# A change to a kernel

A Trainium2 kernel in raw Bass. Each change is traced through the code before it is run; then its result is given, and at the end why.

## The inputs

From the reference program:

~~~python
D_MODEL = 1024
BATCH = 1
SEQ = 1024
DEPTH = 1
CTX_LEN = 256
GRID_W = 64
D_MIX = D_MODEL
GLA_WIDTH = D_MIX // 2
CONV_WIDTH = D_MIX // 4
POOL_WIDTH = D_MIX - GLA_WIDTH - CONV_WIDTH
GLA_HEADS = 4
GLA_DV = GLA_WIDTH // GLA_HEADS
GLA_DK = GLA_DV // 2
GLA_KEY_WIDTH = GLA_HEADS * GLA_DK
GATE_RANK = 16
GATE_TAU = 16.0
CHUNK = 64
CONV_K = 3
CONV_HEADS = 4
POOL_WINDOWS = (2, 4, 8, 16)
POOL_GROUP = POOL_WIDTH // len(POOL_WINDOWS)
D_FF = 4 * D_MODEL
N_MOD = 6
EPS = 1e-6
Q_OFF = 0
K_OFF = Q_OFF + GLA_KEY_WIDTH
V_OFF = K_OFF + GLA_KEY_WIDTH
G_OFF = V_OFF + GLA_WIDTH
R_OFF = G_OFF + 2 * GATE_RANK
CB_OFF = R_OFF + GLA_WIDTH
CC_OFF = CB_OFF + CONV_WIDTH
CH_OFF = CC_OFF + CONV_WIDTH
P_OFF = CH_OFF + CONV_WIDTH
IN_COLS = P_OFF + POOL_WIDTH
kernel_name = 'hybrid_gla_conv_pool_dit_trunk'
_drawn_inputs = setup_inputs
def setup_inputs(seed: int = 0) -> dict:
    key = jax.random.key(seed)
    ks = jax.random.split(key, 20)
    f32 = jnp.float32
    nrm = lambda k, shape, s: jax.random.normal(k, shape, f32) * s
    return {
        'x': nrm(ks[0], (BATCH, SEQ, D_MODEL), 1.0),
        'c': nrm(ks[1], (BATCH, D_MODEL), 1.0),
        'ctx': nrm(ks[2], (BATCH, CTX_LEN, D_MODEL), 1.0),
        'c_ctx': nrm(ks[3], (D_MODEL,), 1.0),
        'w_mod': nrm(ks[4], (DEPTH, D_MODEL, N_MOD * D_MODEL), 0.5 * D_MODEL ** -0.5),
        'b_mod': nrm(ks[5], (DEPTH, N_MOD * D_MODEL), 0.02),
        'norm1_w': 1.0 + nrm(ks[6], (DEPTH, D_MODEL), 0.02),
        'norm2_w': 1.0 + nrm(ks[7], (DEPTH, D_MODEL), 0.02),
        'w_in': nrm(ks[8], (DEPTH, D_MODEL, IN_COLS), D_MODEL ** -0.5),
        'gla_gate_w': nrm(ks[9], (DEPTH, 2, GATE_RANK, GLA_KEY_WIDTH), GATE_RANK ** -0.5),
        'gla_gate_b': jax.random.uniform(ks[10], (DEPTH, 2, GLA_KEY_WIDTH), f32, 1.0, 5.0),
        'gla_norm_w': 1.0 + nrm(ks[11], (DEPTH, GLA_DV), 0.02),
        'conv_w': nrm(ks[12], (DEPTH, CONV_K, CONV_WIDTH), CONV_K ** -0.5),
        'pool_w': nrm(ks[13], (DEPTH, len(POOL_WINDOWS), POOL_GROUP, POOL_GROUP), POOL_GROUP ** -0.5),
        'pool_scale': 1.0 + nrm(ks[14], (DEPTH, POOL_WIDTH), 0.02),
        'w_out': nrm(ks[15], (DEPTH, D_MIX, D_MODEL), D_MIX ** -0.5),
        'w_mlp1': nrm(ks[16], (DEPTH, D_MODEL, D_FF), D_MODEL ** -0.5),
        'w_mlp2': nrm(ks[17], (DEPTH, D_FF, D_MODEL), D_FF ** -0.5),
        'final_norm_w': 1.0 + nrm(ks[18], (D_MODEL,), 0.02),
    }
def setup_inputs(seed=0):
    import zlib
    import numpy as np
    out = dict(_drawn_inputs(seed))
    spreads = {}
    factors = {'norm1_w': 6.302,
     'norm2_w': 41.263,
     'gla_gate_w': 2.749,
     'gla_norm_w': 64.0,
     'pool_scale': 64.0,
     'final_norm_w': 8.427,
     'ctx': 5.58,
     'c_ctx': 8.0,
     'gla_gate_b': 3.481}
    for name, (base, spread) in spreads.items():
        noise = np.random.default_rng([zlib.crc32(name.encode()), seed]).standard_normal(out[name].shape)
        drawn = base * np.exp(spread * noise) if base else spread * noise
        out[name] = __import__('jax').numpy.asarray(drawn.astype(out[name].dtype))
    for name, factor in factors.items():
        out[name] = (out[name] * factor).astype(out[name].dtype)
    return out
~~~

## The kernel

This version passes the check below. Parts that the changes do not touch are left out, as marked.

~~~python
from contextlib import ExitStack
import concourse.bass as bass
from concourse import mybir
F32 = mybir.dt.float32
F32R = mybir.dt.float32r
U8 = mybir.dt.uint8
U32 = mybir.dt.uint32
ALU = mybir.AluOpType
ACT = mybir.ActivationFunctionType
P = 128
D = 1024
KT = D // P
N = 1024
NC = 256
NA = N + NC
HALF = 512
HEADS, DK, DV = 4, 64, 128
CH = 64
# ... lines 19 to 23 left out
WINDOWS = (2, 4, 8, 16)
RANK = 16
# ... lines 26 to 28 left out
CK = D
KIB = 1024
# ... lines 31 to 45 left out
ACC_A, ACC_C, ACC_B = range(3)
PARTS = ((ACC_A, 0, 0, True), (ACC_C, 1, 1, True), (ACC_A, 0, 1, False), (ACC_C, 0, 1, False),
# ... lines 48 to 103 left out
for _g, _q in enumerate((36, 68)):
    put(_q // 8, _q % 8, "md", _g)
for _jobs in PLAN.values():
    _jobs.sort(key=lambda job: (job[0] != "O"))
# ... lines 108 to 124 stand in the diff
S_OF = {job: s for s, job in enumerate(SMALL)}
COLS = {}
_at = 0
for _name, _w in (("cc", 2 * KT), ("bmod", 6 * KT), ("n1", KT), ("n2", KT), ("fw", KT), ("gb", 4),
                  ("gnw", 1), ("cw", 6), ("ps", 2), ("eps", 1), ("one", 1),
                  ("ident", P), ("ones", P), ("inv", 2 * SEG), ("maskf", P), ("maskb", P), ("pw", 2 * P)):
    COLS[_name] = (_at, _at + _w)
    _at += _w
NSMALL = _at
NFIRST = COLS["inv"][0]
def hybrid_trunk(nc, wstream, wg_in, wm1, wm2, xt, ct, small_in, gw_in, out):
    ctx = ExitStack()
    with ctx:
        cursor = [(nc.sbuf_base + 63) // 64 * 64]
        def at(name, shape, dt, offset):
            return nc.alloc_sbuf_tensor_at(name, shape, dt, offset=offset)
# ... lines 141 to 146 left out
        raw = at("raw", [P, 2, KT, P], F32, raw_at)
        w_hi = at("w_hi", [P, 2, KT, P], F32R, w_hi_at)
        w_lo = at("w_lo", [P, 2, KT, P], F32R, w_lo_at)
# ... lines 150 to 156 stand in the diff
        shift_dif = at("shift_dif", [P, KP], F32, GAIN2)
        SMALL_AT = area(NSMALL * 4)
        small = at("small", [P, NSMALL], F32, SMALL_AT)
        def col(name, rows=P):
            a, b = COLS[name]
            return small[0:rows, a:b]
        def one_col(name, i, rows=slice(0, P)):
            return small[rows, COLS[name][0] + i:COLS[name][0] + i + 1]
        ident, ones = col("ident"), col("ones")
        silu_c = at("silu_c", [P, 2 * KT], F32, area(64))
        AB1 = area(KT * 16)
        ab1 = at("ab1", [P, KT, 4], F32, AB1)
# ... lines 169 to 185 left out
        ZB = area(16 * KIB)
# ... lines 187 to 190 left out
        ZT = area(16 * KIB)
        ZF = cursor[0]
        assert nc.sbuf_usable_end - ZF >= 18 * KIB, nc.sbuf_usable_end - ZF
        assert len({place % LINE for place in (raw_at, w_hi_at, w_lo_at, HA, STATE, EARLY, ZB)}) == 1
        xs = at("xs", [P, KT, NA], F32, ZB)
# ... lines 196 to 202 stand in the diff
        c_hi = at("c_hi", [P, KT, NC], F32R, ZT)
        c_lo = at("c_lo", [P, KT, NC], F32R, ZT + 8 * KIB)
# ... lines 205 to 274 left out
        main = ctx.enter_context(nc.psum_tensor("main", [P, 2, N], F32))
        ob = ctx.enter_context(nc.psum_tensor("ob", [P, N], F32))
        sm = ctx.enter_context(nc.psum_tensor("sm", [P, 2, HALF], F32))
        def sem(name):
            return ctx.enter_context(nc.semaphore(name))
        small_in_done = sem("small_loaded")
        masks_loaded = sem("masks_loaded")
        gw_loaded = sem("gw_loaded")
        gw_rounded = sem("gw_rounded")
# ... lines 284 to 291 stand in the diff
        x2_loaded = [sem("x2_loaded0"), sem("x2_loaded1")]
        out_stored = sem("out_stored")
# ... lines 294 to 296 left out
        hi_made = sem("hi_made")
        split_done = sem("split_done")
        tile_done = sem("tile_done")
        main_free = [sem("main_free0"), sem("main_free1")]
        ctx_free = [sem("ctx_free0"), sem("ctx_free1")]
        small_done = sem("small_done")
        small_free = [sem("small_free0"), sem("small_free1")]
        c_exp = sem("c_exp")
# ... lines 305 to 316 stand in the diff
        gate_log = sem("gate_log")
        gate_dif = sem("gate_dif")
# ... lines 319 to 409 left out
        def small_freed(s):
            return small_free[s % 2], s // 2 + 1
# ... lines 412 to 442 left out
        def h_set(j):
            if j in SUM_AT:
                return h_sum[j][:, 0, :, :], h_sum[j][:, 1, :, :]
            half, ks = {0: (0, slice(0, KP)), 5: (0, slice(KP, KT)), 3: (1, slice(KP, KT))}[j]
            return h_hi[half][:, ks, :], h_lo[half][:, ks, :]
        def hid_bank(acc, odd):
# ... lines 449 to 457 stand in the diff
        def product_bank(s, acc, q):
            return bank(((2, 0, 4), (6, 4, 0))[s][acc] + q)
# ... lines 460 to 464 left out
        block = ctx.enter_context(nc.Block())
        @block.sync
# ... lines 467 to 473 stand in the diff
                sp.dma_start(raw[:, t % 2, :, :].rearrange("p k c -> p (k c)"), wstream[t]).then_inc(raw_loaded[t % 2], 16)
            def load_mod(n):
                if n >= 2:
                    sp.wait_ge(mod_taken, n - 1)
# ... lines 478 to 495 stand in the diff
            loads += [(KT * (t - 3) + 3, 1, load_tile, t) for t in range(4, T_OUT + 2)]
            for _, _, load, n in sorted(loads, key=lambda x: (x[0], x[1], x[3])):
                load(n)
            sp.wait_ge(o_done, 2 * HEADS)
            sp.dma_start(X[:, 0:4, :], xt[0:4].rearrange("k p n -> p k n")).then_inc(x2_loaded[0], 16)
# ... lines 501 to 610 left out
            for n, half in enumerate((1, 0)):
                cols = slice(half * HALF, (half + 1) * HALF)
# ... lines 613 to 620 left out
        def _(pool):
            link = chain(pool, pool_chain)
            pool.memset(silu_wide[:, :, :], 0.0).then_inc(wide_cleared, 1)
            pool.wait_ge(small_in_done, 16)
# ... lines 625 to 627 left out
            hi, lo = wg_parts[:, :, 0:2 * RANK], wg_parts[:, :, 2 * RANK:4 * RANK]
            link(pool.tensor_scalar(hi, wg[:, :, :], 1.0, None, ALU.mult))
            pool.tensor_tensor(lo, wg[:, :, :], hi.bitcast(F32), ALU.subtract).then_inc(wg_split, 1)
            def split(b, n, linked):
                pool.tensor_tensor(w_hi[:, b, :, :], raw[:, b, :, :], ones.unsqueeze(1).broadcast_to([P, KT, P]),
                                   ALU.mult).then_inc(linked, 1)
# ... lines 634 to 639 stand in the diff
                for i in (2, 3):
                    pool.wait_ge(*small_freed(S_OF[("u", h, i)]))
                for q in range(NCH - 1):
# ... lines 643 to 648 left out
                    pool.tensor_tensor(tst[DK:P, h % 2, c - 1, :], tst[DK:P, h % 2, c - 1, :], scaled_state[DK:P, :],
                                       ALU.add).then_inc(states_backward, 1)
# ... lines 651 to 739 left out
            for n, half in enumerate((1, 0)):
                cols = slice(half * HALF, (half + 1) * HALF)
# ... lines 742 to 745 left out
        def _(pe):
# ... lines 747 to 775 left out
            def squares_summed(acc_made, nth, s_out, half):
                pe.wait_ge(acc_made, KT + half)
                cols = slice(half * HALF, (half + 1) * HALF)
                pe.matmul(sm[:, half, :], ones, acc2[:, cols], start=True, stop=False)
                pe.wait_ge(sq_last, 2 * nth + half + 1)
                pe.matmul(sm[:, half, :], ones, sq2[:, cols], start=False, stop=True).then_inc(s_out, 1)
            def context_product(m, w_h, w_l, rows):
                for k in range(KT):
                    for w, x, begin, end in ((w_h, c_hi, k == 0, False), (w_h, c_lo, False, False),
                                             (w_l, c_hi, False, k == KT - 1)):
                        ins = pe.matmul(ob[0:rows, (m % 2) * HALF:(m % 2) * HALF + NC], w(k), x[:, k, :],
                                        start=begin, stop=end)
                return ins
            def modulation_rows(j):
# ... lines 790 to 799 stand in the diff
                s = S_OF[("turn", j)]
# ... lines 801 to 813 stand in the diff
            def sums_of(squares, halves, with_context, first, last):
                for half in halves:
                    ins = pe.matmul(main[:, 1, half * HALF:(half + 1) * HALF], ones, squares[:, half * HALF:(half + 1) * HALF],
                                    start=first, stop=last)
# ... lines 818 to 836 stand in the diff
                return s % 2
            def v_to_tokens(h, i):
# ... lines 839 to 844 left out
                ins.then_inc(small_done, 1)
# ... lines 846 to 869 left out
            def updates(h, n):
# ... lines 871 to 876 left out
                for q in range(4):
                    for r, b in enumerate(banks):
                        rows, c = slice(r * CH, (r + 1) * CH), chunks_of(n + r)[q]
# ... lines 880 to 883 left out
            def scores(h, i, d):
# ... lines 885 to 888 left out
                for q in range(4):
                    t = slice((4 * i + q) * P, (4 * i + q + 1) * P)
                    for e, b in enumerate(banks):
                        rows = slice(e * DK, (e + 1) * DK)
# ... lines 893 to 923 left out
            def mod_product(g):
# ... lines 925 to 928 left out
                ins.then_inc(small_done, 1)
            jobs = {"vt": v_to_tokens, "kt": k_to_tokens, "kc": kc_to_tokens, "cs": context_state, "u": updates,
                    "A": scores, "O": outputs, "ns": head_sums, "pl": pool_product, "md": mod_product}
            def gate_products(j):
# ... lines 933 to 940 left out
                pe.matmul(ob[:, (m % 2) * HALF:(m % 2) * HALF + NC], gw_parts[:, j, :], zsb[:, N:NA], start=True, stop=True)
                for half in range(2):
# ... lines 943 to 994 stand in the diff
                m = M_OF[name]
                pe.wait_ge(split_done, t + 1)
                if m <= M_OF["K1"]:
                    pe.wait_ge(*ctx_freed(m - 2))
                    context_product(m, lambda k: w_hi[:, t % 2, k, :], lambda k: w_lo[:, t % 2, k, :], P)
# ... lines 1000 to 1079 left out
            def hidden_products(i, odd, nth=3):
                for n, j in enumerate(HID_ORDER):
                    acc = PARTS[j][0]
# ... lines 1083 to 1100 left out
                    parts = h_set(j)
# ... lines 1102 to 1152 left out
            def last_sums(n, half):
                cols = slice(half * HALF, (half + 1) * HALF)
# ... lines 1155 to 1168 left out
        def _(act):
# ... lines 1170 to 1180 left out
            act.wait_ge(small_in_done, 16)
            act.activation(csig[:, :], col("cc"), ACT.Exp, scale=-1.0).then_inc(c_exp, 1)
            act.wait_ge(ctx_loaded, 16)
            def copy_rows(j):
                s = S_OF[("rows", j)]
# ... lines 1186 to 1198 stand in the diff
            log1(slice(HALF, N), main[:, 1, HALF:N])
            log1(slice(N, NA), ob[:, HALF:HALF + NC])
            act.wait_ge(rs1_made, 2)
            act.activation(rs1[:, HALF:NA], rs1[:, HALF:NA], ACT.Exp, scale=-0.5).then_inc(rs1_made, 1)
            act.wait_ge(sums1_done, 2)
            log1(slice(0, HALF), main[:, 1, 0:HALF])
            act.wait_ge(rs1_made, 4)
            act.activation(rs1[:, 0:HALF], rs1[:, 0:HALF], ACT.Exp, scale=-0.5).then_inc(rs1_made, 1)
            def weight_high(t):
                act.wait_ge(raw_loaded[t % 2], 16 * (t // 2 + 1))
                if t >= 2:
                    act.wait_ge(tile_done, stream_free(t - 2))
# ... lines 1211 to 1237 stand in the diff
                    act.activation(gw_parts[96:128, :, :], gw[96:128, :, :], ACT.Copy)
                    act.activation(gw_hi[64:96, :, :], gw[64:96, :, :], ACT.Copy).then_inc(gw_rounded, 1)
            def v_to_tokens(h, i):
                s = S_OF[("vt", h, i)]
                act.wait_ge(small_done, s + 1)
                if i < 2:
                    act.activation(vtok[:, 4 * i:4 * i + 4, h * DV:(h + 1) * DV],
                                   sm[:, s % 2, :].rearrange("p (t e) -> p t e", t=4), ACT.Copy).then_inc(small_free[s % 2], 1)
                else:
                    act.activation(vct0[:, h * DV:(h + 1) * DV], sm[:, s % 2, 0:DV], ACT.Copy)
                    act.activation(vct1[:, h * DV:(h + 1) * DV], sm[:, s % 2, DV:2 * DV], ACT.Copy).then_inc(small_free[s % 2], 1)
# ... lines 1249 to 1284 left out
            def outputs(h, i):
                if i == 1:
# ... lines 1287 to 1290 left out
                    act.activation(sqo[:, :], ob[:, :], ACT.Square).then_inc(sqo_made, 1)
            def head_sums(h, i):
                s = S_OF[("ns", h, i)]
                act.wait_ge(small_done, s + 1)
                half = slice(i * HALF, (i + 1) * HALF)
                rsqrt(rso[:, half], sm[:, s % 2, :], DV, rso_made, small_freed(s))
            def pool_product(i, half):
                s = S_OF[("pl", i, half)]
                act.wait_ge(small_done, s + 1)
                act.activation(ypool[:, i, half * HALF:(half + 1) * HALF], sm[:, s % 2, :], ACT.Copy,
                               scale=one_col("ps", i)).then_inc(small_free[s % 2], 1)
            jobs = {"vt": v_to_tokens, "kt": k_to_tokens, "kc": kc_to_tokens, "cs": context_state, "u": updates,
                    "mx": decay_states, "O": outputs,
# ... lines 1304 to 1310 stand in the diff
                act.activation(zsb[64:96, :], zsb[0:32, :].bitcast(F32), ACT.Copy).then_inc(z_copied, 1)
            def after_v(h, m):
                if h >= 1:
                    act.wait_ge(small_done, S_OF[("vt", h - 1, 2)] + 1)
                act.activation(vtmp[:, N:NA], ob[:, (m % 2) * HALF:(m % 2) * HALF + NC], ACT.Copy).then_inc(ctx_free[m % 2], 1)
                act.activation(vtmp[:, 0:N], main[:, m % 2, :], ACT.Copy).then_inc(main_free[m % 2], 1)
            def gates(j):
                m = M_OF[f"g{j}"]
                act.wait_ge(gate_min, j + 1)
                act.activation(t2[:, 0:N], main[:, m % 2, :], ACT.Abs, bias=one_col("gb", j)).then_inc(main_free[m % 2], 1)
                act.activation(t2[:, N:NA], ob[:, (m % 2) * HALF:(m % 2) * HALF + NC], ACT.Abs,
                               bias=one_col("gb", j)).then_inc(ctx_free[m % 2], 1)
# ... lines 1323 to 1389 left out
            def residual_squares(m0, acc_made, sq_made, nth, sums_done, rs_made, before, between, after):
                def square(i, b):
# ... lines 1392 to 1395 left out
                    if nth == 0:
                        act.activation(xg[:, :, bass.ds(i * 2 + b, 1), :],
                                       X[:, bass.ds(i * 2 + b, 1), :].rearrange("p k (h c) -> p h k c", h=2), ACT.Copy,
                                       scale=gain2[:, bass.ds(i * 2 + b, 1)]).then_inc(xg_made, 1)
# ... lines 1400 to 1402 left out
                def square_half(k, half, s_out):
                    cols = slice(half * HALF, (half + 1) * HALF)
                    act.activation(sq2[:, cols], X[:, k, cols], ACT.Square).then_inc(s_out, 1)
                def scale_half(k, half):
                    if nth == 0:
                        cols = slice(half * HALF, (half + 1) * HALF)
# ... lines 1409 to 1640 left out
            def scale_out(n, half):
                cols = slice(half * HALF, (half + 1) * HALF)
# ... lines 1643 to 1645 left out
            def last_rsqrt(n, half):
                act.wait_ge(sums3_done, n + 1)
                dst = rs2[:, half * HALF:(half + 1) * HALF]
                act.activation(dst, bank(2 + n), ACT.Ln, bias=col("eps"), scale=1.0 / D).then_inc(rs3_log, 1)
                act.wait_ge(rs3_log, n + 1)
                act.activation(bank(4 + n), dst, ACT.Exp, scale=-0.5).then_inc(rs3_made, 1)
                act.activation(dst, dst, ACT.Exp, scale=-0.5).then_inc(rs3_copied, 1)
# ... lines 1653 to 1659 left out
            scale_out(1, 0)
        @block.vector
# ... lines 1662 to 1667 stand in the diff
            tt(silu_c[:, :], csig[:, :], col("cc"), ALU.mult)
            dve.wait_ge(wide_cleared, 1)
            tt(silu_wide[:, :, 0:2], csig[:, :].rearrange("p (k v) -> p k v", v=2),
               col("cc").rearrange("p (k v) -> p k v", v=2), ALU.mult)
# ... lines 1672 to 1748 stand in the diff
            weight_low(1)
            dve.wait_ge(tile_done, 1)
            dve.tensor_copy(zsb[96:128, 0:N], main[32:64, 0, :])
            dve.tensor_copy(zsb[96:128, N:NA], ob[32:64, 0:NC])
            dve.wait_ge(z_copied, 1)
            tt(zsb[32:64, 0:N], main[0:32, 0, :], zsb[0:32, 0:N].bitcast(F32), ALU.subtract).then_inc(main_free[0], 1)
            tt(zsb[32:64, N:NA], ob[0:32, 0:NC], zsb[0:32, N:NA].bitcast(F32), ALU.subtract).then_inc(ctx_free[0], 1)
            def chain_states(h, part):
                if part == 0:
                    for i in (2, 3):
                        dve.wait_ge(*small_freed(S_OF[("u", h, i)]))
# ... lines 1760 to 1842 left out
            def after_p(i, m):
# ... lines 1844 to 1852 left out
                for r in range(2):
                    rows, w = slice(64 * r, 64 * r + 64), WINDOWS[2 * i + r]
# ... lines 1855 to 2062 left out
            def add_out(i, odd, n, acc, at, row, half):
                dve.wait_ge(hid_prod, i * NPART + (at + 1 - 2 * NPART))
                dve.wait_ge(y_copied, i * 3 + (-3 if n == 1 else -5 if n == 0 else -4))
                y = hid_block(odd, row, half)
                tt(y, y, hid_bank(acc, odd), ALU.add).then_inc(y_added, 1)
# ... lines 2068 to 2104 left out
            t_low(0, 0, 6)
            sum_low(3)
            w1_low(2, 5, 0)
# ... lines 2108 to 2118 stand in the diff
            t_low(1, 1, 4)
            t_low(1, 1, 6)
            third_out(2, 0)
# ... lines 2122 to 2162 left out
            def read(c, s, j, pairs=(0, 1)):
                acc, row, half, _ = PARTS[j]
                cols = slice(half * HALF, (half + 1) * HALF)
# ... lines 2166 to 2228 left out
            def scale_out(n, half, blocks):
                cols = slice(half * HALF, (half + 1) * HALF)
# ... lines 2231 to 2258 left out
    at = {}
# ... lines 2260 to 2263 left out
        at[name] = start
# ... lines 2265 to 2267 left out
        cols = slice(c * CK, (c + 1) * CK)
# ... lines 2269 to 2271 left out
    wm1 = w_mod[:, :2 * D].reshape(KT, P, 2, KT // 2, 2, P).transpose(3, 1, 0, 4, 2, 5).reshape(KT // 2, P, 4 * KT * P)
# ... lines 2273 to 2284 left out
    parts = {
        "cc": np.stack([by_feature(a["c"][0]), by_feature(a["c_ctx"])], axis=2),
        "bmod": by_feature(a["b_mod"][0]), "n1": by_feature(a["norm1_w"][0]), "n2": by_feature(a["norm2_w"][0]),
        "fw": by_feature(a["final_norm_w"]), "gb": a["gla_gate_b"][0].reshape(2, HEADS, DK).transpose(0, 2, 1).reshape(P, HEADS),
        "gnw": by_feature(a["gla_norm_w"][0]),
        "cw": a["conv_w"][0].reshape(3, 2, P).transpose(2, 1, 0),
# ... lines 2291 to 2296 left out
    small = np.zeros((P, NSMALL), np.float32)
    for name, (lo, hi) in COLS.items():
# ... lines 2299 to 2314 left out
~~~

## The check

Each version is built for the chip and then run in the instruction-level simulator with its race detector on. The run must end, and the outputs must be finite and agree with the reference within bounds. A version can fail by a data race, a semaphore race, a deadlock, NaN or inf, wrong values, a read of memory that it has not written, or a refusal by the build. The simulator fills memory that was never written with NaN and refuses most reads of bytes that still belong to an earlier tile.

## Change 1, to the kernel above

~~~diff
--- before.py
+++ after.py
@@ -108,17 +108,14 @@
 MIX_ORDER = [0, 1, 6, 7, 4, 2, 3, 5]
 GROUPS = 4
 ROWS = 32 * GROUPS
-SHIFTED_FIRST = 3
-FILL = (18, 2)
-SQ_ADDED = (1, 2, 3, 5, 6)
-COPY_AT = {0: 1, 2: 2, 4: 3}
+FILL = (9, 1)
 LOW_AT = 3
 H_ORDER = (4, 5, 6, 7, 0, 1, 2, 3)
 OUT_DVE = (6, 6)
 OUT_POOL = tuple(KT - _n for _n in OUT_DVE)
 OUT_ORDER = ((0, 1, 2, 6, 3, 7, 4, 5), (0, 1, 2, 3, 6, 4, 7, 5))
 BANKED = ("vt", "kt", "kc", "cs", "u", "A", "ns", "pl", "md")
-SMALL = [(_name, _j) for _j in range(KT // 2) for _name in ("rows", "turn")]
+SMALL = [(_name, _j) for _j in range(KT) for _name in ("rows", "turn")]
 for _t in range(NPROJ):
     for _s in range(KT):
         SMALL += [job for job in PLAN.get((_t, _s), ()) if job[0] in BANKED]
@@ -150,7 +147,7 @@
         HA = area(64 * KIB)
         a_hi = at("a_hi", [P, KT, N], F32R, HA)
         a_lo = at("a_lo", [P, KT, N], F32R, HA + 32 * KIB)
-        wmod = [at(f"wmod{j}", [P, KT, HALF], F32, HA + place * KIB) for j, place in enumerate((0, 32, 16, 48))]
+        wmod = [at(f"wmod{j}", [P, KT, 2 * P], F32, HA + (j % 2 * 32 + j // 2 * 8) * KIB) for j in range(KT)]
         mods = at("mods", [P, 4, KT], F32, area(KT * 16))
         GAIN2 = area(KT * 4)
         gain2 = at("gain2", [P, KT], F32, GAIN2)
@@ -196,7 +193,7 @@
         sq1 = at("sq1", [P, 2, NA], F32, ZA + 8 * KIB)
         acc1 = at("acc1", [P, NA], F32, ZA + 28 * KIB)
         rs1 = at("rs1", [P, NA], F32, ZF)
-        mrow = at("mrow", [ROWS, 2, HALF], F32, ZF + 5 * KIB)
+        mrow = at("mrow", [ROWS, 2, 2 * P], F32, ZF + 5 * KIB)
         silu_wide = at("silu_wide", [P, KT, 32], F32, ZE + 9 * KIB)
         fold = at("fold", [P, 2], F32, ZE + 10 * KIB)
         acc1b = at("acc1b", [P, NA], F32, ZA + 18 * KIB)
@@ -284,8 +281,7 @@
         gw_split = sem("gw_split")
         z_copied = sem("z_copied")
         wg_loaded = sem("wg_loaded")
-        wmod_loaded = [sem(f"wmod_loaded{j}") for j in range(KT // 2)]
-        x_loaded = [sem(f"x_loaded{k}") for k in range(KT)]
+        x_wmod_loaded = [sem(f"x_wmod_loaded{k}") for k in range(KT)]
         ctx_loaded = sem("ctx_loaded")
         raw_loaded = [sem("raw_loaded0"), sem("raw_loaded1")]
         mbuf_loaded = [sem("mbuf_loaded0"), sem("mbuf_loaded1")]
@@ -305,12 +301,14 @@
         c_ready = sem("c_ready")
         wide_cleared = sem("wide_cleared")
         x_scaled = sem("x_scaled")
-        ab_made = sem("ab_made")
         sq1_made = sem("sq1_made")
         acc1_made = sem("acc1_made")
+        sums1_read = sem("sums1_read")
         sums1_done = sem("sums1_done")
         rs1_made = sem("rs1_made")
-        h1_made = sem("h1_made")
+        c1_scaled = sem("c1_scaled")
+        c1_hi = sem("c1_hi")
+        c1_lo = sem("c1_lo")
         h1_hi = sem("h1_hi")
         h1_lo = sem("h1_lo")
         gate_min = sem("gate_min")
@@ -449,9 +447,10 @@
             return bank({ACC_A: 4 if odd else 5, ACC_B: 6, ACC_C: 7}[acc])
         def hid_block(odd, row, half):
             return hid[odd][:, row, half * HALF:(half + 1) * HALF]
-        SUM_FIRST = {0: acc1, 4: acc1b}
-        def sq_place(k):
-            return SQ_ADDED.index(k) if k in SQ_ADDED else len(SQ_ADDED)
+        def square_place(k):
+            return (acc1[:, :], acc1b[:, :], sq1[:, 0, :], sq1[:, 1, :], acc1[:, :], acc1b[:, :], sq1[:, 1, :], sq1[:, 0, :])[k]
+        def ab_ready(k):
+            return small_freed(S_OF[("turn", k)])
         def bank(n):
             return (main[:, n // 2, (n % 2) * HALF:(n % 2 + 1) * HALF] if n < 4 else
                     ob[:, (n - 4) * HALF:(n - 3) * HALF] if n < 6 else sm[:, n - 6, :])
@@ -467,7 +466,9 @@
         def _(sp):
             sp.dma_start(small[:, 0:NFIRST], small_in[:, 0:NFIRST]).then_inc(small_in_done, 16)
             def load_wmod(j):
-                sp.dma_start(wmod[j][:, :, :].rearrange("p k c -> p (k c)"), wm1[j]).then_inc(wmod_loaded[j], 16)
+                sp.wait_ge(sq1_made, j + 1)
+                sp.dma_start(wmod[j][:, :, :], wm1[j // 2].rearrange("p (k j c) -> p k j c", j=2, c=2 * P)[:, :, j % 2, :]
+                             ).then_inc(x_wmod_loaded[j], 16)
             def load_tile(t):
                 if t >= 2:
                     sp.wait_ge(split_done, t - 1)
@@ -478,18 +479,19 @@
                 sp.dma_start(mbuf[:, n % 2, :], wm2[MODS_EARLY[n // KT], n % KT]).then_inc(mbuf_loaded[n % 2], 16)
             sp.dma_start(xs[:, :, N:NA], ct).then_inc(ctx_loaded, 16)
             for k in range(KT):
-                sp.dma_start(xs[:, k, 0:N], xt[k]).then_inc(x_loaded[k], 16)
+                sp.dma_start(xs[:, k, 0:N], xt[k]).then_inc(x_wmod_loaded[k], 16)
             load_wmod(0)
             sp.dma_start(wg[:, :, :].rearrange("p k c -> p (k c)"), wg_in).then_inc(wg_loaded, 16)
+            load_wmod(1)
             load_tile(0)
-            load_wmod(1)
-            load_wmod(2)
-            load_wmod(3)
+            for j in range(2, KT):
+                load_wmod(j)
             sp.dma_start(gw[:, :, :].rearrange("r h c -> r (h c)"), gw_in).then_inc(gw_loaded, 16)
             sp.dma_start(small[:, NFIRST:NSMALL], small_in[:, NFIRST:NSMALL]).then_inc(masks_loaded, 16)
             for t in range(1, 4):
                 load_tile(t)
             sp.wait_ge(h1_lo, KT)
+            sp.wait_ge(c1_lo, KT)
             slot = {n: KT * (j + 1) + 1 for j, part in enumerate(IN_GATES) for n in part}
             slot.update({n: q for q, n in MOD_SLOT.items()})
             loads = [(slot[max(n - 2, 0)], 0, load_mod, n) for n in range(2 * KT)]
@@ -634,6 +636,25 @@
                 pool.wait_ge(linked, n)
                 pool.tensor_tensor(w_lo[:, b, :, :], raw[:, b, :, :], w_hi[:, b, :, :].bitcast(F32),
                                    ALU.subtract).then_inc(split_done, 1)
+            def scale_context(k):
+                pool.tensor_tensor(xs[:, k, N:NA], xs[:, k, N:NA], rs1[:, N:NA], ALU.mult).then_inc(c1_scaled, 1)
+            def context_low(k):
+                pool.wait_ge(c1_hi, k + 1)
+                pool.tensor_tensor(c_lo[:, k, :], xs[:, k, N:NA], c_hi[:, k, :].bitcast(F32), ALU.subtract).then_inc(c1_lo, 1)
+            pool.wait_ge(rs1_made, 3)
+            scale_context(0)
+            scale_context(1)
+            pool.wait_ge(raw_loaded[0], 16)
+            pool.tensor_tensor(w_hi[:, 0, :, :], raw[:, 0, :, :], ones.unsqueeze(1).broadcast_to([P, KT, P]),
+                               ALU.mult).then_inc(hi_made, 1)
+            context_low(0)
+            pool.wait_ge(hi_made, 1)
+            pool.tensor_tensor(w_lo[:, 0, :, :], raw[:, 0, :, :], w_hi[:, 0, :, :].bitcast(F32),
+                               ALU.subtract).then_inc(split_done, 1)
+            for k in range(2, KT):
+                scale_context(k)
+                context_low(k - 1)
+            context_low(KT - 1)
             def backward_states(h):
                 if h <= 1:
                     pool.wait_ge(*((masks_made, 2), (pads_made, 2))[h])
@@ -790,10 +811,10 @@
                 s = S_OF[("rows", j)]
                 if s >= 2:
                     pe.wait_ge(*small_freed(s - 2))
-                pe.wait_ge(wmod_loaded[j], 16)
+                pe.wait_ge(x_wmod_loaded[j], 32)
                 for k in range(KT):
                     g = k % GROUPS
-                    ins = pe.matmul(sm[32 * g:32 * g + 32, s % 2, :], silu_wide[:, k, :], wmod[j][:, k, :],
+                    ins = pe.matmul(sm[32 * g:32 * g + 32, s % 2, 0:2 * P], silu_wide[:, k, :], wmod[j][:, k, :],
                                     start=(k < GROUPS), stop=(k >= KT - GROUPS))
                 ins.then_inc(small_done, 1)
             def modulation_turned(j):
@@ -801,13 +822,13 @@
                 if s >= 2:
                     pe.wait_ge(*small_freed(s - 2))
                 pe.wait_ge(*small_freed(S_OF[("rows", j)]))
-                for q in range(4):
+                for q in range(2):
                     ins = pe.matmul(sm[:, s % 2, 2 * q:2 * q + 2], mrow[:, j % 2, q * P:(q + 1) * P], fold[0:ROWS, :],
                                     start=True, stop=True)
                 ins.then_inc(small_done, 1)
             def keep_busy(count):
                 for _ in range(count):
-                    pe.matmul(sm[:, 0, 0:NFIRST], ones, small[:, 0:NFIRST], start=True, stop=True)
+                    pe.matmul(main[:, 0, 0:NFIRST], ones, small[:, 0:NFIRST], start=True, stop=True)
             pe.wait_ge(small_in_done, 16)
             keep_busy(FILL[0])
             pe.wait_ge(c_ready, 1)
@@ -818,19 +839,25 @@
                 if with_context:
                     ins = pe.matmul(ob[:, HALF:HALF + NC], ones, squares[:, N:NA], start=first, stop=last)
                 return ins
+            both_halves = (1, 0)
+            pe.wait_ge(sq1_made, 1)
+            sums_of(square_place(0), both_halves, True, True, False).then_inc(sums1_read, 1)
+            pe.wait_ge(sq1_made, 2)
+            sums_of(square_place(1), both_halves, True, False, False).then_inc(sums1_read, 1)
+            pe.wait_ge(acc1_made, 1)
+            sums_of(square_place(2), both_halves, True, False, False).then_inc(sums1_read, 1)
+            pe.wait_ge(acc1_made, 2)
+            sums_of(square_place(4), both_halves, True, False, False)
             pe.wait_ge(acc1_made, 3)
-            sums_of(acc1, (0, 1), True, True, False)
-            keep_busy(FILL[1])
-            pe.wait_ge(acc1_made, len(SQ_ADDED))
-            sums_of(acc1b, (1,), True, False, False)
-            pe.wait_ge(sq1_made, KT)
-            sums_of(sq1[:, (KT - 1) % 2, :], (1,), True, False, True).then_inc(sums1_done, 1)
-            sums_of(acc1b, (0,), False, False, False)
-            sums_of(sq1[:, (KT - 1) % 2, :], (0,), False, False, True).then_inc(sums1_done, 1)
+            sums_of(square_place(7), (1,), True, False, True).then_inc(sums1_done, 1)
+            pe.wait_ge(acc1_made, 4)
+            sums_of(square_place(7), (0,), False, False, True).then_inc(sums1_done, 1)
             modulation_rows(0)
             modulation_turned(0)
             modulation_rows(1)
+            keep_busy(FILL[1])
             modulation_turned(1)
+            keep_busy(FILL[1])
             def begin_small(job):
                 s = S_OF[job]
                 pe.wait_ge(*small_freed(s - 2))
@@ -943,52 +970,56 @@
                     ins = pe.matmul(main[:, m % 2, half * HALF:(half + 1) * HALF], gw_parts[:, j, :],
                                     zsb[:, half * HALF:(half + 1) * HALF], start=True, stop=True)
                 ins.then_inc(tile_done, 1)
-            def first_product_of(k, m, rows, parts):
+            def first_product_of(k, m, rows, parts, first=True, last=True):
                 for n, (w, x, c) in enumerate(parts):
-                    begin, end = k == 0 and n == 0, k == KT - 1 and n == len(parts) - 1
+                    begin, end = first and k == 0 and n == 0, last and k == KT - 1 and n == len(parts) - 1
                     for half in range(2):
                         pe.matmul(main[rows, m, half * HALF:(half + 1) * HALF], w,
                                   x[:, k, half * HALF:(half + 1) * HALF], start=begin, stop=end)
                     ins = pe.matmul(ob[rows, m * HALF:m * HALF + NC], w, c[:, k, :], start=begin, stop=end)
                 return ins
             def gate_part(k):
-                pe.wait_ge(h1_lo, k + 1)
                 wide, narrow = slice(0, 4 * RANK), slice(0, 2 * RANK)
                 both, hi = wg_parts[:, k, :], wg_parts[:, k, 0:2 * RANK]
-                if k < KT - 1:
-                    first_product_of(k, 0, wide, [(both, a_hi, c_hi)])
+                def highs():
+                    return first_product_of(k, 0, wide, [(both, a_hi, c_hi)])
+                def lows():
+                    pe.wait_ge(h1_lo, k + 1)
+                    pe.wait_ge(c1_lo, k + 1)
                     for half in range(2):
                         pe.matmul(main[narrow, 0, half * HALF:(half + 1) * HALF], hi,
                                   a_lo[:, k, half * HALF:(half + 1) * HALF], start=False, stop=False)
                     pe.matmul(ob[narrow, 0:NC], hi, c_lo[:, k, :], start=False, stop=False)
+                pe.wait_ge(h1_hi, k + 1)
+                pe.wait_ge(c1_hi, k + 1)
+                if k < KT - 1:
+                    highs()
+                    lows()
                 else:
-                    for half in range(2):
-                        pe.matmul(main[narrow, 0, half * HALF:(half + 1) * HALF], hi,
-                                  a_lo[:, k, half * HALF:(half + 1) * HALF], start=False, stop=False)
-                    pe.matmul(ob[narrow, 0:NC], hi, c_lo[:, k, :], start=False, stop=False)
-                    first_product_of(k, 0, wide, [(both, a_hi, c_hi)]).then_inc(tile_done, 1)
+                    lows()
+                    highs().then_inc(tile_done, 1)
             def value_part(k):
                 if k == 0:
+                    pe.wait_ge(hi_made, 1)
+                first_product_of(k, 1, slice(0, P), [(w_hi[:, 0, k, :], a_hi, c_hi), (w_hi[:, 0, k, :], a_lo, c_lo)], last=False)
+                if k == 0:
                     pe.wait_ge(split_done, 1)
-                ins = first_product_of(k, 1, slice(0, P), [(w_hi[:, 0, k, :], a_hi, c_hi), (w_hi[:, 0, k, :], a_lo, c_lo),
-                                                           (w_lo[:, 0, k, :], a_hi, c_hi)])
+                ins = first_product_of(k, 1, slice(0, P), [(w_lo[:, 0, k, :], a_hi, c_hi)], first=False)
                 if k == KT - 1:
                     ins.then_inc(tile_done, 1)
             pe.wait_ge(wg_split, 1)
             gate_part(0)
+            modulation_rows(2)
             value_part(0)
-            modulation_rows(2)
-            gate_part(1)
             modulation_turned(2)
-            value_part(1)
-            modulation_rows(3)
-            gate_part(2)
-            value_part(2)
-            modulation_turned(3)
-            for k in range(3, KT):
+            for k in range(1, KT - 1):
+                if k + 2 < KT:
+                    modulation_rows(k + 2)
                 gate_part(k)
-                if k >= 4:
-                    value_part(k - 1)
+                if k + 2 < KT:
+                    modulation_turned(k + 2)
+                value_part(k)
+            gate_part(KT - 1)
             value_part(KT - 1)
             gate_products(0)
             for t, name in enumerate(PROJ[1:], 1):
@@ -1186,13 +1217,14 @@
                 act.wait_ge(small_done, s + 1)
                 if j >= 2:
                     act.wait_ge(small_done, S_OF[("turn", j - 2)] + 1)
-                act.activation(mrow[:, j % 2, :], sm[0:ROWS, s % 2, :], ACT.Copy).then_inc(small_free[s % 2], 1)
+                act.activation(mrow[:, j % 2, :], sm[0:ROWS, s % 2, 0:2 * P], ACT.Copy).then_inc(small_free[s % 2], 1)
             for k in range(KT):
-                act.wait_ge(x_loaded[k], 16)
-                if k in SQ_ADDED[2:] + (KT - 1,):
-                    act.wait_ge(acc1_made, sq_place(k) - 1)
-                act.activation(SUM_FIRST[k][:, :] if k in SUM_FIRST else sq1[:, sq_place(k) % 2, :], xs[:, k, :],
-                               ACT.Square).then_inc(sq1_made, 1)
+                act.wait_ge(x_wmod_loaded[k], 16)
+                if k in (4, 5, 7):
+                    act.wait_ge(sums1_read, {4: 1, 5: 2, 7: 3}[k])
+                elif k == 6:
+                    act.wait_ge(acc1_made, 1)
+                act.activation(square_place(k), xs[:, k, :], ACT.Square).then_inc(sq1_made, 1)
             def log1(cols, src):
                 act.activation(rs1[:, cols], src, ACT.Ln, bias=col("eps"), scale=1.0 / D).then_inc(rs1_made, 1)
             act.wait_ge(sums1_done, 1)
@@ -1211,27 +1243,26 @@
                 if t >= 1:
                     act.wait_ge(split_done, t)
                 act.activation(w_hi[:, t % 2, :, :], raw[:, t % 2, :, :], ACT.Copy).then_inc(hi_made, 1)
-            weight_high(0)
-            copy_rows(0)
             for k in range(KT):
-                act.wait_ge(x_scaled, k + 3 if k < 2 else k + 4)
-                act.wait_ge(ab_made, k // 2 + 1)
+                act.wait_ge(*ab_ready(k))
                 if k == 0:
-                    act.activation(a_hi[:, k, :], xs[:, k, 0:N], ACT.Identity, bias=ab1[:, k, 0:1], scale=ab1[:, k, 2:3])
-                    act.activation(c_hi[:, k, :], xs[:, k, N:NA], ACT.Identity, bias=ab1[:, k, 1:2],
-                                   scale=ab1[:, k, 3:4]).then_inc(h1_hi, 1)
-                elif k < SHIFTED_FIRST:
-                    act.activation(xs[:, k, 0:N], xs[:, k, 0:N], ACT.Identity, bias=ab1[:, k, 0:1], scale=ab1[:, k, 2:3])
-                    act.activation(xs[:, k, N:NA], xs[:, k, N:NA], ACT.Identity, bias=ab1[:, k, 1:2],
-                                   scale=ab1[:, k, 3:4]).then_inc(h1_made, 1)
-                    act.wait_ge(h1_made, k)
-                    act.activation(a_hi[:, k, :], xs[:, k, 0:N], ACT.Copy)
-                    act.activation(c_hi[:, k, :], xs[:, k, N:NA], ACT.Copy).then_inc(h1_hi, 1)
+                    for half in (1, 0):
+                        cols = slice(half * HALF, (half + 1) * HALF)
+                        act.wait_ge(x_scaled, 2 - half)
+                        ins = act.activation(a_hi[:, k, cols], xs[:, k, cols], ACT.Identity, bias=ab1[:, k, 0:1],
+                                             scale=ab1[:, k, 2:3])
+                        if half == 1:
+                            copy_rows(1)
+                    ins.then_inc(h1_hi, 1)
                 else:
-                    act.activation(a_hi[:, k, :], xs[:, k, 0:N], ACT.Identity, bias=ab1[:, k, 0:1])
-                    act.activation(c_hi[:, k, :], xs[:, k, N:NA], ACT.Identity, bias=ab1[:, k, 1:2]).then_inc(h1_hi, 1)
-                if k in COPY_AT:
-                    copy_rows(COPY_AT[k])
+                    act.wait_ge(x_scaled, k + 3)
+                    act.activation(a_hi[:, k, :], xs[:, k, 0:N], ACT.Identity, bias=ab1[:, k, 0:1]).then_inc(h1_hi, 1)
+                act.wait_ge(c1_scaled, k + 1)
+                act.activation(c_hi[:, k, :], xs[:, k, N:NA], ACT.Identity, bias=ab1[:, k, 1:2], scale=ab1[:, k, 3:4])
+                act.activation(xs[:, k, N:NA], xs[:, k, N:NA], ACT.Identity, bias=ab1[:, k, 1:2],
+                               scale=ab1[:, k, 3:4]).then_inc(c1_hi, 1)
+                if k + 2 < KT:
+                    copy_rows(k + 2)
                 if k == 4:
                     act.wait_ge(gw_loaded, 16)
                     act.activation(gw_parts[0:64, :, :], gw[0:64, :, :], ACT.Copy)
@@ -1304,7 +1335,8 @@
                     "ns": head_sums, "pl": pool_product}
             def after_g():
                 act.wait_ge(tile_done, 1)
-                act.wait_ge(x_scaled, KT + 3)
+                act.wait_ge(x_scaled, KT + 2)
+                act.wait_ge(c1_scaled, KT)
                 act.activation(zsb[0:32, 0:N], main[0:32, 0, :], ACT.Copy)
                 act.activation(zsb[0:32, N:NA], ob[0:32, 0:NC], ACT.Copy).then_inc(z_copied, 1)
                 act.wait_ge(z_copied, 1)
@@ -1662,6 +1694,8 @@
         def _(dve):
             link = chain(dve, dve_chain)
             tt, ts, stt = dve.tensor_tensor, dve.tensor_scalar, dve.scalar_tensor_tensor
+            dve.wait_ge(small_in_done, 16)
+            ts(mods[:, 0, :], small[:, COLS["bmod"][0] + KT:COLS["bmod"][0] + 2 * KT], 1.0, None, ALU.add)
             dve.wait_ge(c_exp, 1)
             link(ts(csig[:, :], csig[:, :], 1.0, None, ALU.add))
             link(dve.reciprocal(csig[:, :], csig[:, :]))
@@ -1672,77 +1706,54 @@
             link(tt(fold[:, :], ident[:, 0:2], ident[:, 32:34], ALU.add))
             link(tt(fold[:, :], fold[:, :], ident[:, 64:66], ALU.add))
             tt(fold[:, :], fold[:, :], ident[:, 96:98], ALU.add).then_inc(c_ready, 1)
-            def modulation(j):
-                s = S_OF[("turn", j)]
+            def modulation(k):
+                s = S_OF[("turn", k)]
                 dve.wait_ge(small_done, s + 1)
-                for q in range(2):
-                    i = 2 * j + q
-                    ts(ab1[:, i, 0:2], sm[:, s % 2, 4 * q:4 * q + 2], one_col("bmod", i), None, ALU.add)
-                    ins = ts(ab1[:, i, 2:4], sm[:, s % 2, 4 * q + 2:4 * q + 4], one_col("bmod", KT + i), 1.0, ALU.add, ALU.add)
-                ins.then_inc(small_free[s % 2], 1)
-                dve.wait_ge(*small_freed(s))
-                ts(ab1[:, 2 * j, 2:4], ab1[:, 2 * j, 2:4], one_col("n1", 2 * j), None, ALU.mult)
-                ts(ab1[:, 2 * j + 1, 2:4], ab1[:, 2 * j + 1, 2:4], one_col("n1", 2 * j + 1), None, ALU.mult).then_inc(ab_made, 1)
-                dve.wait_ge(ab_made, j + 1)
-            for n, k in enumerate(SQ_ADDED):
-                dve.wait_ge(sq1_made, k + 1)
-                acc = acc1 if k < 4 else acc1b
-                tt(acc[:, :], acc[:, :], sq1[:, n % 2, :], ALU.add).then_inc(acc1_made, 1)
-                dve.wait_ge(acc1_made, n + 1)
+                ts(ab1[:, k, 2:4], sm[:, s % 2, 2:4], mods[:, 0, k:k + 1], one_col("n1", k), ALU.add, ALU.mult)
+                ts(ab1[:, k, 0:2], sm[:, s % 2, 0:2], one_col("bmod", k), None, ALU.add).then_inc(small_free[s % 2], 1)
+                dve.wait_ge(*ab_ready(k))
+            dve.wait_ge(sq1_made, 4)
+            tt(square_place(2), square_place(2), square_place(3), ALU.add).then_inc(acc1_made, 1)
+            dve.wait_ge(sq1_made, 6)
+            tt(square_place(4), square_place(4), square_place(5), ALU.add).then_inc(acc1_made, 1)
+            dve.wait_ge(sq1_made, 8)
+            for cols in (slice(HALF, NA), slice(0, HALF)):
+                tt(square_place(7)[:, cols], square_place(7)[:, cols], square_place(6)[:, cols], ALU.add).then_inc(acc1_made, 1)
             def low1(k):
                 dve.wait_ge(h1_hi, k + 1)
-                dve.wait_ge(small_done, S_OF[("rows", 1 if k < KT // 2 else 3)] + 1)
-                if k < SHIFTED_FIRST:
-                    h1 = sq1[:, 0, :] if k == 0 else xs[:, k, :]
-                    if k == 0:
-                        dve.wait_ge(x_scaled, 5)
-                    tt(a_lo[:, k, :], h1[:, 0:N], a_hi[:, k, :].bitcast(F32), ALU.subtract)
-                    tt(c_lo[:, k, :], h1[:, N:NA], c_hi[:, k, :].bitcast(F32), ALU.subtract).then_inc(h1_lo, 1)
+                dve.wait_ge(small_done, S_OF[("rows", k // 2 * 2 + 1)] + 1)
+                if k == 0:
+                    dve.wait_ge(x_scaled, 3)
+                    tt(a_lo[:, k, :], sq1[:, 0, 0:N], a_hi[:, k, :].bitcast(F32), ALU.subtract).then_inc(h1_lo, 1)
                 else:
                     stt(out=a_lo[:, k, :], in0=xs[:, k, 0:N], scalar=ab1[:, k, 0:1], in1=a_hi[:, k, :].bitcast(F32),
-                        op0=ALU.add, op1=ALU.subtract)
-                    stt(out=c_lo[:, k, :], in0=xs[:, k, N:NA], scalar=ab1[:, k, 1:2], in1=c_hi[:, k, :].bitcast(F32),
                         op0=ALU.add, op1=ALU.subtract).then_inc(h1_lo, 1)
-            def scale_part(k, cols):
-                return tt(xs[:, k, cols], xs[:, k, cols], rs1[:, cols], ALU.mult)
             def scale1(k):
-                if k < SHIFTED_FIRST:
-                    scale_part(k, slice(0, NA)).then_inc(x_scaled, 1)
-                else:
-                    stt(out=xs[:, k, 0:N], in0=xs[:, k, 0:N], scalar=ab1[:, k, 2:3], in1=rs1[:, 0:N], op0=ALU.mult, op1=ALU.mult)
-                    stt(out=xs[:, k, N:NA], in0=xs[:, k, N:NA], scalar=ab1[:, k, 3:4], in1=rs1[:, N:NA], op0=ALU.mult,
-                        op1=ALU.mult).then_inc(x_scaled, 1)
+                stt(out=xs[:, k, 0:N], in0=xs[:, k, 0:N], scalar=ab1[:, k, 2:3], in1=rs1[:, 0:N], op0=ALU.mult,
+                    op1=ALU.mult).then_inc(x_scaled, 1)
             def weight_low(t):
                 dve.wait_ge(hi_made, t + 1)
                 tt(w_lo[:, t % 2, :, :], raw[:, t % 2, :, :], w_hi[:, t % 2, :, :].bitcast(F32),
                    ALU.subtract).then_inc(split_done, 1)
-            dve.wait_ge(rs1_made, 3)
-            for k in range(2):
-                scale_part(k, slice(HALF, NA)).then_inc(x_scaled, 1)
-            dve.wait_ge(rs1_made, 5)
-            for k in range(2):
-                scale_part(k, slice(0, HALF)).then_inc(x_scaled, 1)
-            weight_low(0)
-            modulation(0)
-            dve.wait_ge(x_scaled, 3)
-            ts(sq1[:, 0, 0:N], xs[:, 0, 0:N], ab1[:, 0, 2:3], ab1[:, 0, 0:1], ALU.mult, ALU.add)
-            ts(sq1[:, 0, N:NA], xs[:, 0, N:NA], ab1[:, 0, 3:4], ab1[:, 0, 1:2], ALU.mult, ALU.add).then_inc(x_scaled, 1)
+            s = S_OF[("rows", 0)]
+            dve.wait_ge(small_done, s + 1)
+            dve.tensor_copy(mrow[:, 0, :], sm[0:ROWS, s % 2, 0:2 * P]).then_inc(small_free[s % 2], 1)
+            for half in (1, 0):
+                cols = slice(half * HALF, (half + 1) * HALF)
+                dve.wait_ge(rs1_made, 5 - 2 * half)
+                tt(xs[:, 0, cols], xs[:, 0, cols], rs1[:, cols], ALU.mult).then_inc(x_scaled, 1)
+                if half == 1:
+                    modulation(0)
+            dve.wait_ge(x_scaled, 2)
+            ts(sq1[:, 0, 0:N], xs[:, 0, 0:N], ab1[:, 0, 2:3], ab1[:, 0, 0:1], ALU.mult, ALU.add).then_inc(x_scaled, 1)
             low1(0)
-            scale1(2)
-            modulation(1)
-            low1(1)
-            scale1(3)
-            low1(2)
-            modulation(2)
-            scale1(4)
-            low1(3)
-            scale1(5)
-            low1(4)
-            modulation(3)
-            scale1(6)
-            low1(5)
-            scale1(7)
-            low1(6)
+            for k in range(1, KT):
+                modulation(k)
+                scale1(k)
+                if k < 3:
+                    low1(k)
+                elif k > 3:
+                    low1(k - 1)
             dve.wait_ge(gw_rounded, 1)
             tt(gw_parts[64:96, :, :], gw[64:96, :, :], gw_hi[64:96, :, :].bitcast(F32), ALU.subtract).then_inc(gw_split, 1)
             low1(KT - 1)
@@ -2108,11 +2119,11 @@
             for j in T_ORDER[:2]:
                 t_low(1, 1, j)
             w1_low(2, 6, 0)
-            add_out(2, 0, 1, ACC_A, 4, 1, 1)
             for n in (1, 2, 3):
                 t_made(1, 1, n, "plain")
             t_low(1, 1, 1)
             t_low(1, 1, 2)
+            add_out(2, 0, 1, ACC_A, 4, 1, 1)
             w1_low(3, 0, 1)
             t_made(1, 1, 4, "plain")
             t_low(1, 1, 5)
~~~

### Trace

1. Inventory, in diff order.
- Constants: `FILL` becomes (9, 1). `SMALL` starts with 16 jobs instead of 8.
- `wmod` becomes eight 8 KiB tiles over `a_hi`/`a_lo`. `mrow` shrinks to 2 KiB.
- Semaphores: `x_wmod_loaded[k]` merges two lists. `sums1_read`, `c1_scaled`, `c1_hi`, `c1_lo` are new. `ab_made` and `h1_made` go.
- `square_place` and `ab_ready` are new.
- SP: each wmod load waits for `sq1_made`, and there is an extra wait on `c1_lo`.
- Pool takes context scaling, context lows and weight tile 0.
- PE: rows and turn per feature block, `keep_busy` into `main[:, 0]`, a new sum sequence, `gate_part`/`value_part` split.
- ACT: square waits, new high loop, `after_g` waits.
- DVE: `mods` bias, modulation per k, square adds, lows, and one `add_out` moved later.

2. `x_wmod_loaded[k]`: can the wait for 16 be met by the wmod DMA? `load_wmod(j)` first does `sp.wait_ge(sq1_made, j + 1)`. The (j+1)-th increment comes from ACT after its wait for 16 on semaphore j. So the second DMA is issued only after the first has fully landed and been observed; 32 then means both. j=0, j=3 and j=7 behave alike. SP never blocks on anything that depends on wmod here, since the x loads are already issued.

3. Source layout: `wm1[j // 2]` has 4096 columns ordered (k, within-pair, shift/scale, c). With j=2 and c=256 the slice `j % 2` gives 256 columns, shift then scale. `modulation_turned` writes columns 0:2 for shift and 2:4 for scale. DVE forms (scale + (bmod+1)) * n1 and shift + bmod, the same algebra as before. `mods[:, 0, :]` is written at the DVE's start; linked instructions with waits follow before modulation reads it.

4. Overlay: `wmod` even j covers `a_hi` blocks j and j+1, odd j covers `a_lo` blocks j-1 and j. ACT writes `a_hi[k]` after `ab_ready(k)`, meaning turn k and hence rows k. For k=0,1 this needs rows 0; for k=2,3 rows 2; for k=7 rows 6. All are earlier jobs. DVE writes `a_lo[k]` after `rows` of `k // 2 * 2 + 1`: 1, 1, 3, 3, 5, 5, 7, 7. That covers every odd tile.

5. Squares. Places: 0 acc1, 1 acc1b, 2 sq1[0], 3 sq1[1], 4 acc1, 5 acc1b, 6 sq1[1], 7 sq1[0]. Square 4 waits `sums1_read` 1 (PE read acc1), 5 waits 2, 6 waits `acc1_made` 1 (DVE read sq1[1]), 7 waits `sums1_read` 3 (PE read sq1[0]). The final add is halved as HALF:NA, then 0:HALF. PE at `acc1_made` 3 uses half 1 and context, both in the first slice, and at 4 uses half 0. Starts occur only in the first call; banks 2, 3 and 5 each end with one stop. All eight squares enter once: 0, 1, 2+3, 4+5, 7+6.

6. PSUM collisions: after `sums1_done` 1, ACT reads bank 3 and bank 5 while PE writes bank 2. `keep_busy` writes 359 columns of bank 0, where nobody reads yet. `gate_part(0)` later restarts bank 0. `value_part(0)` restarts banks 2 and 3 and ob's second bank, after `h1_hi`, which depends on `rs1_made` 5. Rows use sm bank 0 and turns sm bank 1, and each reuse waits `small_freed(s-2)`.

7. For the rows jobs, `small_free[0]` is now incremented once by DVE (rows 0), then by ACT. PE issues rows 1 only after value 1, so the increments are ordered. PE order is rows0, turn0, rows1, turn1, rows2, turn2, rows3 and so on, matching `SMALL`. The prefix grows by eight, so parity of later jobs stays, and the first later job waits for rows 7's release.

8. Does the first block deadlock? DVE copies rows 0, PE turns 0, DVE runs modulation(0). ACT does half 1 of `a_hi[0]`, then `copy_rows(1)`, which needs rows 1; PE issues that without ACT. Then turn 1 follows. ACT needs `x_scaled` 2, which DVE reaches after modulation(0) and `rs1_made` 5, already produced by ACT. Pool has given `c1_scaled` 1, so `c1_hi` 1 follows before `copy_rows(2)`. PE `gate_part(0)` obtains `h1_lo` 1 and `c1_lo` 1, then issues rows 2.

9. Middle and last trips. At k=3 PE issues rows 5, then needs `h1_lo` 4. `low1(3)` is in the DVE's k=4 trip behind modulation(4); turn 4 was issued in PE's k=2 trip. At k=5, rows 7 precede gate 5, whose `low1(5)` follows modulation(6), and turn 6 was issued at k=4. Gate 6 needs `low1(6)` after modulation(7); turn 7 was issued at k=5, and its `copy_rows(7)` closes ACT's k=5 trip. `low1(7)` waits `gw_rounded` from ACT's k=4 trip. No cycle.

10. Counts: `x_scaled` is 1, 2 for the halves, 3 for the sq1 copy, then k+3. ACT waits k+3, and the last value 10 equals `KT + 2`. The sq1[0] overwrite comes after `rs1_made` 5, hence after both PE readers.

11. Context: Pool multiplies after `rs1_made` 3, which covers N:NA. ACT makes `c_hi`, then rewrites `xs` in place, incrementing on the later instruction. Pool subtracts after `c1_hi`. Pool touches only N:NA while DVE touches 0:N. PE waits `c1_hi` and `c1_lo`. All of Pool's operands are SBUF, as GpSimd requires; the Trainium skill's PSUM page bars it from PSUM.

12. Weight 0: Pool issues `hi_made` 1, waits for it, and issues `split_done` 1. ACT's `weight_high(1)` waits `split_done` 1, so `hi_made` 2 is ordered after. PE's high products wait `hi_made` 1, low products `split_done` 1. Starts and stops occur once per bank.

13. Lifetimes: `silu_wide`, `fold` and `mrow` are now read until turn 7, before `tile_done` 1. `mrow` at ZF+5 KiB starts exactly where the 5120-byte `rs1` ends. Where `gw_parts` lies relative to `fold` is left out.

14. The moved `add_out(2, 0, 1, ACC_A, 4, 1, 1)`: may PE need its `y_added` before the products that `t_made(1, 1, 1..3)` or the `t_low` calls wait for? The order of `add_out` calls among themselves seems unchanged, so counts keep their meaning. The PE waits that decide this are left out; it remains an open deadlock risk.

15. Weighing: every printed dependency closes. The riskiest new access is the `a_lo` write over the odd `wmod` tiles, closed by `small_done` for `("rows", k // 2 * 2 + 1)`. Residual risk sits in the moved `add_out` and unseen placements. The forecast is a pass.

Verdict before the run: it passes the check (chance of passing: 77 in 100).

### Result

The version passed the check. It also gave the right result on a Trainium2 chip.

## Why change 1 passed

A near version failed with a semaphore race:

~~~text
SemaphoreRace: Activation (I-5848) waits for semaphore $107 x_wmod_loaded0 >= 16, which can be met by SP (I-201) (incremented it to 16) and also by SP (I-209) (incremented it to 32): on hardware the wait may pass after either.
~~~

From that version to this one:

~~~diff
--- before.py
+++ after.py
@@ -467,4 +467,5 @@
             sp.dma_start(small[:, 0:NFIRST], small_in[:, 0:NFIRST]).then_inc(small_in_done, 16)
             def load_wmod(j):
+                sp.wait_ge(sq1_made, j + 1)
                 sp.dma_start(wmod[j][:, :, :], wm1[j // 2].rearrange("p (k j c) -> p k j c", j=2, c=2 * P)[:, :, j % 2, :]
                              ).then_inc(x_wmod_loaded[j], 16)
~~~

The easiest place to break is the semaphore shared by two DMAs. Each `x_wmod_loaded[k]` receives 16 from the load of `xs[:, k, 0:N]` and 16 from the load of `wmod[k]`. ACT squares block k after `act.wait_ge(x_wmod_loaded[k], 16)`.

The near version lacked `sp.wait_ge(sq1_made, j + 1)`. SP could issue both DMAs with no wait between them, only the seven other x loads, and the checker reported that ACT's wait for 16 on `x_wmod_loaded0` could be met by I-201 (to 16) or by I-209 (to 32). I-201 is likely the load of x block 0 and I-209 that of `wmod[0]`.

The rule comes from the message, and the DMA page gives the chip's reason. A DMA's 16 increments come from engines that finish independently, so with two DMAs in flight the second's early increments can complete the first's count while x data is still missing.

The added line closes it. Increment j + 1 of `sq1_made` comes from the square of block j, which ACT issues only after its wait for 16 has passed. The wmod load therefore starts after x has landed, and PE's wait for 32 means both. It cannot deadlock, because all eight x loads are issued before `load_wmod(0)` and no square depends on wmod.

The trace in hindsight. The forecast was right. Step 2 decided it: it asked whether the wmod DMA could meet the wait for 16, and closed that with `sp.wait_ge(sq1_made, j + 1)`. The recount agrees on 359 columns, `rs1` of 5120 bytes, the `low1` waits on rows 1, 1, 3, 3, 5, 5, 7, 7 and the last `x_scaled` of 10. Step 13 left the place of `gw_parts` open and step 14 left the PE waits around the moved `add_out` open, both on left-out lines. The simulator pass settles those two doubts for its run, and the chip gave the right result.

To carry over. When a change merges the semaphores of two DMAs into one and a consumer still waits for the first 16 alone, check that the second DMA is issued only after the consumer's wait for the first 16 has been passed, or at least after all 16 of the first DMA's increments, and that the gate placed before it does not itself depend on the second DMA.
